# A change to a kernel

A Trainium2 kernel in raw Bass. Each change is traced through the code before it is run; then its result is given, and at the end why.

## The inputs

From the reference program:

~~~python
D_MODEL = 1024
BATCH = 1
SEQ = 256
DEPTH = 2
CHUNK = 64
Q_BLOCK = 128
EPS = 1e-6
NEG_INF = -1e30
GM_WIDTH = 512
GM_GROUPS = 4
GM_CH = GM_WIDTH // GM_GROUPS
GM_SPAN = 128
MLA_HEADS = 4
MLA_Q_RANK = 256
MLA_KV_RANK = 128
MLA_NOPE = 128
MLA_ROPE = 64
MLA_V = 128
ROPE_THETA = 10000.0
DIFF_HEADS = 4
DIFF_HEAD = 64
DIFF_V = 2 * DIFF_HEAD
REL_BUCKETS = 32
REL_MAX_DIST = 128
N_BRANCH = 3
BRANCH_WIDTH = 512
FFN_DENSE = 2816
N_EXPERTS = 8
TOP_K = 2
FFN_EXPERT = 3584
N_DENSE = (DEPTH + 1) // 2
N_MOE = DEPTH // 2
A_COLS = 2 * GM_WIDTH
C_Q_COLS = DIFF_HEADS * 2 * DIFF_HEAD
C_K_COLS = DIFF_HEADS * 2 * DIFF_HEAD
C_V_COLS = DIFF_HEADS * DIFF_V
IN_SIZES = (A_COLS, MLA_Q_RANK, MLA_KV_RANK, MLA_ROPE, C_Q_COLS, C_K_COLS, C_V_COLS)
IN_SPLITS = tuple(int(v) for v in np.cumsum(IN_SIZES)[:-1])
IN_WIDTH = int(sum(IN_SIZES))
kernel_name = 'hybrid_gmlp_mla_diffattn_moe_encoder'
~~~

The reference program's inputs, by name, type and shape:

~~~text
x: float32 [1, 256, 1024]
g_mix: float32 [2, 1024]
w_in: float32 [2, 1024, 3008]
gm_ln_g: float32 [2, 512]
gm_ln_b: float32 [2, 512]
gm_w_s: float32 [2, 4, 128, 128]
gm_b_s: float32 [2, 4, 128]
mla_g_cq: float32 [2, 256]
mla_g_ckv: float32 [2, 128]
mla_w_uq: float32 [2, 256, 768]
mla_w_ukv: float32 [2, 128, 1024]
diff_lq1: float32 [2, 64]
diff_lk1: float32 [2, 64]
diff_lq2: float32 [2, 64]
diff_lk2: float32 [2, 64]
diff_g_sub: float32 [2, 128]
rel_bias: float32 [32, 4]
w_gate: float32 [2, 3, 1024, 1024]
b_gate: float32 [2, 3, 1024]
w_branch: float32 [2, 3, 512, 1024]
w_o: float32 [2, 1024, 1024]
g_ffn: float32 [2, 1024]
ffn_w1: float32 [1, 1024, 2816]
ffn_w3: float32 [1, 1024, 2816]
ffn_w2: float32 [1, 2816, 1024]
moe_router: float32 [1, 1024, 8]
moe_w1: float32 [1, 8, 1024, 3584]
moe_w3: float32 [1, 8, 1024, 3584]
moe_w2: float32 [1, 8, 3584, 1024]
g_final: float32 [1024]
~~~

## The kernel

This version passes the check below. Parts that the changes do not touch are left out, as marked.

~~~python
import math
from contextlib import ExitStack
import concourse.bass as bass
from concourse import mybir
F32 = mybir.dt.float32
F32R = mybir.dt.float32r
I32 = mybir.dt.int32
ALU = mybir.AluOpType
ACT = mybir.ActivationFunctionType
AX = mybir.AxisListType
P = 128
TOKENS, D, DEPTH = 256, 1024, 2
NB = TOKENS // P
KD = D // P
# ... lines 15 to 17 left out
HEADS = 4
GM = 512
QR, KVR, NOPE, ROPE, VD = 256, 128, 128, 64, 128
HD = 64
QC = NOPE + ROPE
CW = QR + KVR + ROPE
FD, FE, NE = 2816, 3584, 8
# ... lines 25 to 28 left out
COLS = 32
TILES = P // COLS
SLOT = P
# ... lines 32 to 35 left out
LIGHT, CAP = PLAN.count("L"), 64
# ... lines 37 to 57 left out
def pair_units(p):
    return pair_width(p) // 256
ORDER = [(p, m, q) for p, m in ((0, 0), (0, 1), (1, 0), (1, 1), (0, 2), (2, 0), (2, 1), (1, 2), (3, 0), (3, 1), (2, 2), (3, 2))
# ... lines 61 to 67 stand in the diff
def first_before(n):
    users = [m for m in range(n) if FIRST[m] == FIRST[n]]
    return users[-1] + 1 if users else 0
def early_after(n):
    ends = [last_unit(G_BRS[1]), group_units(G_GATES[5])[0], last_unit(G_GATES[5]), last_unit(G_GATES[5]),
            last_unit(G_BRS[2]), last_unit(G_BRS[3]), last_unit(G_BRS[4])]
    return (DEPTH - 1) * LAYER0_UNITS + ends[n] + RAW
def loads_before(s, n):
    k = n % RING
    if isinstance(s, int) and s == 0:
        return FIRST[:n].count(FIRST[n])
# ... lines 79 to 90 left out
RING, EHI, EHI_WORK = 14, 4, 3
HI_OF = [n % 4 if n < 36 else (n - 36) % 3 for n in range(UNITS)]
# ... lines 93 to 106 left out
G_ROUTE = R_FFN + KD
# ... lines 108 to 110 left out
T_LOW = T_IOTA + SLOT + 1
# ... lines 112 to 119 left out
MIX_UNITS = 34
G_DQ, G_DK, G_C, G_DV, G_V, G_U = range(6)
G_GATES = [6, 7, 8, 9, 10, 13]
G_BRS = [11, 12, 14, 15, 16, 17]
G_O = 18
# ... lines 125 to 132 stand in the diff
        return [MIX_UNITS - 4 + g - G_O, MIX_UNITS - 2 + g - G_O]
    first = sum(1 if i in G_BRS else 2 for i in range(g))
    return [first] if g in G_BRS else [first, first + 1]
def last_unit(g):
    return group_units(g)[-1]
MIX_USES = (
    [(f"D{i}", i % 4) for i in range(8)]
# ... lines 140 to 147 left out
USES = (
# ... lines 149 to 151 left out
def nth_use(key):
    at = [k for k, _ in USES].index(key)
    bank = USES[at][1]
    return bank, sum(b == bank for _, b in USES[:at + 1])
def lambda_init(layer):
    return 0.8 - 0.6 * math.exp(-0.3 * layer)
def encoder(nc, ins, out):
    ctx = ExitStack()
    with ctx:
        arena_bytes = 211456
        base = -(-nc.sbuf_base // 512) * 512 + 1024
        ctx.enter_context(nc.sbuf_tensor("arena", [P, arena_bytes // 4], F32))
        def at(name, offset, shape, dtype=F32):
            size = 4
            for n in shape[1:]:
                size *= n
            assert offset + size <= arena_bytes, name
            return nc.alloc_sbuf_tensor_at(name, shape, dtype, offset=base + offset)
        place = [0]
        def keep(name, shape, dtype=F32):
            size = 4
            for n in shape[1:]:
                size *= n
            t = at(name, place[0], shape, dtype)
            place[0] += -(-size // 32) * 32
            return t
        X = keep("X", [P, NB, D])
        over_xn = place[0]
        xn = keep("xn", [P, NB, D])
        over_h = place[0]
# ... lines 182 to 187 stand in the diff
        tab = keep("tab", [P, T_W])
        pcol = keep("pcol", [P, ROWS])
        gsub = keep("gsub", [P, DEPTH])
# ... lines 191 to 202 left out
        place[0] = -(-place[0] // 512) * 512
# ... lines 204 to 207 left out
        raw = [w(f"raw{i}", 8192 * i, [P, 4, 512]) for i in range(RAW)]
        wlo = [w(f"wlo{i}", 8192 * i, [P, 4, 512], F32R) for i in range(RAW)]
        whi = [w(f"whi{i}", 8192 * (RAW + i), [P, 4, 512], F32R) for i in range(HI)]
# ... lines 211 to 262 left out
        rsb = xn[:, 0, 0:TOKENS]
# ... lines 264 to 266 left out
        fsil = w("fsil", o, [P, 4, TOKENS])
        fh = w("fh", o + 4096, [P, 4, TOKENS])
        fhi = [w(f"fhi{i}", o + 8192 + 8192 * i, [P, 4, TOKENS], F32R) for i in range(2)]
        flo = [w(f"flo{i}", o + 12288 + 8192 * i, [P, 4, TOKENS], F32R) for i in range(2)]
# ... lines 271 to 277 stand in the diff
        elo = [w(f"elo{i}", a, [P, 2048], F32R) for i, a in enumerate(at_unit)]
        o += 8192 * (RING - 4)
        extra = {f"E{i}": w(f"extra{i}", 8192 * i, [P, 2048]) for i in range(EHI_WORK)}
        extra["E3"] = at("extra3", over_h, [P, 2048])
        extra["H"] = w("extra4", o, [P, 2048])
        hehi = w("hehi", o, [P, KD, SLOT], F32R)
        helo = w("helo", o + 4096, [P, KD, SLOT], F32R)
        gfin = w("gfin", o, [P, D])
# ... lines 286 to 307 left out
        place[0] = work + o
# ... lines 309 to 339 left out
        place[0] = -(-place[0] // 512) * 512
        ealo = keep("ealo", [P, 8, SLOT], F32R)
        he32 = keep("he32", [P, KD, CAP])
        big = [ctx.enter_context(nc.psum_tensor(f"big{i}", [P, 2, 512], F32)) for i in range(2)]
        small = ctx.enter_context(nc.psum_tensor("small", [P, 4, 512], F32))
        def sem(name):
            return ctx.enter_context(nc.semaphore(name))
# ... lines 347 to 359 left out
        raw_in = [sem(f"raw_in{i}") for i in range(RAW)]
        first_in = sem("first_in")
        first_hi = sem("first_hi")
        hi_ready = sem("hi_ready")
        lo_ready = sem("lo_ready")
        unit_done = sem("unit_done")
        filled = [sem(f"filled{i}") for i in range(4)]
        freed = [sem(f"freed{i}") for i in range(4)]
# ... lines 368 to 379 left out
        norm_lo = sem("norm_lo")
        first_block = sem("first_block")
# ... lines 382 to 407 left out
        gate_sum = sem("gate_sum")
        gate_done = [sem(f"gate_done{i}") for i in range(2)]
        br_read = [sem(f"br_read{i}") for i in range(2)]
# ... lines 411 to 416 stand in the diff
        fhi_ready = sem("fhi_ready")
        flo_ready = sem("flo_ready")
        router_in = sem("router_in")
# ... lines 420 to 428 left out
        extra_in = {n: sem(f"extra_in{n}") for n in EXTRAS if FIRST[n] in ("H", "E3")}
# ... lines 430 to 469 left out
        skew = nc.dram_tensor("skew", [P, HEADS * (2 * TOKENS - 1)], F32, kind="Internal")
# ... lines 471 to 474 left out
        def mixer_unit(l, u):
            g = next(g for g in range(MIX_GROUPS) if u in group_units(g))
            j = group_units(g).index(u)
            if g < 6:
                c0 = (DQ0, DK0, C0, DV0, V0, U0)[g]
                cols = CW if g == G_C else 512
                src = w_in[l, 512 * j:512 * j + 512, c0:c0 + cols]
            elif g in G_GATES:
                n, half = divmod(G_GATES.index(g), 2)
                src = w_gate[l, n, 512 * j:512 * j + 512, 512 * half:512 * half + 512]
            elif g in G_BRS:
                n, half = divmod(G_BRS.index(g), 2)
                src = w_branch[l, n, :, 512 * half:512 * half + 512]
            else:
# ... lines 489 to 510 stand in the diff
        def unit_in(engine, s, n):
            if isinstance(s, int) and s == 0 and n in extra_in:
                engine.wait_ge(extra_in[n], 16)
            elif isinstance(s, int) and s == 0 and n in EXTRAS:
                i = int(FIRST[n][1])
                engine.wait_ge(raw_in[i], 16 * (len(range(i, NU, RAW)) + 1))
            else:
                k = FIRST[n] if isinstance(s, int) and s == 0 else n % RING
# ... lines 519 to 523 left out
        def load_first(engine, n):
            src = ins["experts"][0, n, :, :]
# ... lines 526 to 529 left out
            engine.dma_start(raw_unit(0, n)[:, :], src).then_inc(done, 16)
# ... lines 531 to 541 left out
        def turn_tiles(t):
            p, half = divmod(t, 2)
            part = slice(4 * half, 4 * half + 4)
            hi, lo = hidden_tiles(p)
            return hi[:, part, :], lo[:, part, :]
# ... lines 547 to 553 stand in the diff
            return ap.unsqueeze(axis).to_broadcast(shape)
        block = ctx.enter_context(nc.Block())
        @block.sync
        def _(sp):
            for b in range(NB):
                sp.dma_start(X[:, b, :], ins["x"][0, b * P:(b + 1) * P, :]).then_inc(x_in[b], 16)
            for u in range(NU):
                src, kt, cols = units[u]
                if u == 3:
                    sp.dma_start(tab[:, P:T_W], ins["table"][:, P:T_W]).then_inc(tab_in, 16)
                if u >= RAW:
                    sp.wait_ge(unit_done, u - RAW + 1)
                if u == 0:
# ... lines 567 to 573 stand in the diff
                    if n == 2:
                        sp.wait_ge(br_read[0], 3 * (DEPTH - 1) + 1)
                    elif n == 6:
                        sp.wait_ge(br_read[1], 3 * (DEPTH - 1) + 2)
                    load_first(sp, n)
            for n in range(FIRST_EARLY, UNITS):
                if n == 7:
                    sp.wait_ge(unit_done, group_end(DEPTH - 1, G_BRS[5]))
                elif n == 8:
                    sp.wait_ge(br_read[1], 3 * DEPTH)
                elif n == 9:
                    sp.wait_ge(merged_ready, 4 * DEPTH)
                    sp.wait_ge(freed[3], nth_use((DEPTH - 1, "MT3"))[1])
                elif n == 11:
                    sp.wait_ge(unit_done, NU - 2)
                elif n == 14:
                    sp.wait_ge(unit_done, NU - 1)
                elif n == 16:
                    sp.wait_ge(unit_done, NU)
                elif n == 18:
                    sp.wait_ge(route_pe, 1)
                elif n > 18:
                    sp.wait_ge(eunit_done, first_before(n))
                load_first(sp, n)
            def load_expert(s, e):
                for n in range(UNITS):
                    sp.wait_ge(eunit_done, UNITS * s + (n - RING + 1))
                    src = ins["experts"][bass.ds(e, 1), n, :, :].rearrange("e p n -> p (e n)")
# ... lines 602 to 615 left out
        def _(pool):
            pool.dma_start(rb[:, :], ins["rel_bias"]).then_inc(rel_in, 16)
            pool.dma_start(onehot[:, :], ins["onehot"]).then_inc(rel_in, 16)
            def gate_bias(l):
                bank, n = nth_use((l, "CT1"))
                for i in range(6):
# ... lines 622 to 627 left out
                    part = slice(512 * (i % 2), 512 * (i % 2) + 512)
# ... lines 629 to 640 left out
            for i, name in enumerate(("diff_lq1", "diff_lk1", "diff_lq2", "diff_lk2")):
                src = ins[name].rearrange("(a l) d -> a (l d)", a=1).to_broadcast([P, DEPTH * HD])
# ... lines 643 to 693 left out
        def flat2(ap):
            return ap.rearrange("p a n -> p (a n)")
        @block.scalar
        def _(act):
            split = [0]
            def split_to(n):
                while split[0] <= min(n, NU - 1):
                    u = split[0]
                    _, kt, cols = units[u]
                    act.wait_ge(raw_in[u % RAW], 16 * (u // RAW + 1))
                    if u >= HI:
                        act.wait_ge(unit_done, u - HI + 1)
                    act.activation(whi[u % HI][:, 0:kt, 0:cols], raw[u % RAW][:, 0:kt, 0:cols],
                                   ACT.Copy).then_inc(hi_ready, 1)
                    split[0] += 1
            def turned_hi(n, gain, half):
                for k in range(4 * half, 4 * half + 4):
                    act.wait_ge(norm_turned, 4 * n + k // 2 + 1)
                    act.activation(hhi[:, k, :], norm_place(n, k), ACT.Copy,
                                   scale=pcol[:, gain + k:gain + k + 1]).then_inc(norm_hi, 1)
            def squares_of(n):
                for half in range(2):
                    for b in range(NB if n else 1):
                        if n:
                            act.wait_ge(x_ready, 4 * n - 4 + 2 * half + b + 1)
                        part = slice(512 * half, 512 * half + 512)
# ... lines 720 to 722 left out
            def deviation(n):
                act.wait_ge(var_ready, n + 1)
                act.activation(nsd[:, n, :], nvar[:, n, :], ACT.Sqrt, scale=1.0 / D, bias=eps[:, :]).then_inc(sd_ready, 1)
            def norm(n, gain, u):
                if n == 0:
# ... lines 728 to 733 left out
                    act.activation(whi[0][:, 0:2, :], raw[0][:, 0:2, :], ACT.Copy).then_inc(first_hi, 1)
                    deviation(n)
                    act.wait_ge(raw_in[0], 16)
                    act.activation(whi[0][:, 2:4, :], raw[0][:, 2:4, :], ACT.Copy).then_inc(hi_ready, 1)
# ... lines 738 to 746 left out
            def copy_small(l, use, dst, cols=512):
                bank, n = nth_use((l, use))
                act.wait_ge(filled[bank], n)
                act.activation(dst, small[:, bank, 0:cols], ACT.Copy).then_inc(freed[bank], 1)
            def round_small(l, use, dst, ready, scale=1.0):
                bank, n = nth_use((l, use))
                act.wait_ge(filled[bank], n)
                act.activation(dst, small[:, bank, :], ACT.Copy, scale=scale).then_inc(ready, 1)
            def gate(l, i):
                n, half = divmod(i, 2)
                part = gates[n][:, :, 512 * half:512 * half + 512]
                act.wait_ge(gate_sum, 6 * l + i + 1)
                act.activation(part, part, ACT.Tanh, scale=0.5).then_inc(gate_done[G_GATES[i] % 2], 1)
            def mixer(l):
                u0 = l * LAYER0_UNITS
                norm(2 * l, R_MIX + KD * l, u0)
                split_to(u0 + 4)
                act.wait_ge(unit_done, group_end(l, G_DQ))
                act.activation(flat2(qdT[:, :, :]), flat2(big[0][:, :, :]), ACT.Copy).then_inc(qd_ready, 1)
                split_to(u0 + 8)
                act.wait_ge(unit_done, group_end(l, G_C))
# ... lines 768 to 778 left out
                act.wait_ge(unit_done, group_end(l, G_V))
# ... lines 780 to 836 left out
                for j in range(2):
                    bank, n = nth_use((l, f"AV{j}"))
                    act.wait_ge(freed[bank], n)
# ... lines 840 to 850 left out
                round_small(l, "PV1", flat2(bhi[1][:, 2:4, :]), bh_ready[1])
# ... lines 852 to 854 left out
                round_small(l, "DT0", flat2(bhi[2][:, 0:2, :]), bh_ready[2], gsub[:, l:l + 1])
                round_small(l, "DT1", flat2(bhi[2][:, 2:4, :]), bh_ready[2], gsub[:, l:l + 1])
                gate(l, 5)
                for half in range(2):
                    split_to(u0 + 31 + half)
                    for k in (2 * half, 2 * half + 1):
                        round_small(l, f"MT{k}", flat2(hhi[:, 2 * k:2 * k + 2, :]), mhi_ready, 0.5)
                split_to(u0 + MIX_UNITS)
            def dense():
# ... lines 864 to 876 stand in the diff
            act.wait_ge(eps_ready, 1)
            mixer(0)
            dense()
            mixer(1)
            def unit_hi(s, n):
# ... lines 882 to 890 left out
                if n == 0:
                    act.activation(ehi[0][:, 0:1024], eraw[0][:, 0:1024], ACT.Copy).then_inc(ehi_begun, 1)
                    act.activation(ehi[0][:, 1024:2048], eraw[0][:, 1024:2048], ACT.Copy).then_inc(ehi_ready, 1)
                    return
                act.activation(ehi[HI_OF[n]][:, :], eraw[n % RING][:, :], ACT.Copy).then_inc(ehi_ready, 1)
# ... lines 896 to 916 left out
            def turned(s, t):
                act.wait_ge(hid_turned, HE * wides_before(s) + t + 1)
                hi, _ = turn_tiles(t)
# ... lines 920 to 1025 left out
        def _(dve):
            steps = [0]
            def own(ins):
                steps[0] += 1
                ins.then_inc(dve_step, 1)
                dve.wait_ge(dve_step, steps[0])
            split = [0]
            def split_to(n):
                while split[0] <= min(n, NU - 1):
                    u = split[0]
                    _, kt, cols = units[u]
                    dve.wait_ge(hi_ready, u + 1)
                    dve.tensor_tensor(wlo[u % RAW][:, 0:kt, 0:cols], raw[u % RAW][:, 0:kt, 0:cols],
                                      whi[u % HI][:, 0:kt, 0:cols].bitcast(F32), ALU.subtract).then_inc(lo_ready, 1)
                    split[0] += 1
# ... lines 1041 to 1056 left out
            def norm(n, gain, u):
                if n == 0:
                    dve.wait_ge(x_in[1], 16)
                    for half in range(2):
                        part = slice(512 * half, 512 * half + 512)
# ... lines 1062 to 1077 left out
            def wait_filled(l, use):
                bank, n = nth_use((l, use))
                dve.wait_ge(filled[bank], n)
                return bank
            def rest_small(l, use, dst, hi, hi_sem, hi_count, scale=1.0):
                bank = wait_filled(l, use)
                dve.wait_ge(hi_sem, hi_count)
                dve.scalar_tensor_tensor(dst, small[:, bank, :], scale, hi.bitcast(F32), ALU.mult,
                                         ALU.subtract).then_inc(freed[bank], 1)
            def negated_max(scores, dst, c, keys):
                return dve.tensor_reduce(dst, scores[:, :, c:c + keys], AX.X, ALU.max, negate=True)
            def rope(x1, x2, cos, sin, t1, t2, out1, out2):
                dve.tensor_tensor(t1, x1, cos, ALU.mult)
                own(dve.tensor_tensor(t2, x2, sin, ALU.mult))
                own(dve.tensor_tensor(out1, t1, t2, ALU.subtract))
# ... lines 1093 to 1098 left out
            def diff_scores(l, j):
                for i in range(4 * j, 4 * j + 4):
                    bank = wait_filled(l, f"D{i}")
# ... lines 1102 to 1104 left out
                    d.then_inc(freed[bank], 1)
                dve.wait_ge(freed[3], nth_use((l, f"D{4 * j + 3}"))[1])
# ... lines 1107 to 1109 left out
            def unit_lo(s, n):
                dve.wait_ge(ehi_ready, UNITS * wides_before(s) + n + 1)
                dve.tensor_tensor(elo[n % RING][:, :], eraw[n % RING][:, :],
                                  ehi[HI_OF[n]][:, :].bitcast(F32), ALU.subtract).then_inc(elo_ready, 1)
# ... lines 1114 to 1121 left out
            def mixer(l):
                u0 = l * LAYER0_UNITS
                norm(2 * l, R_MIX + KD * l, u0)
                if l == 0:
# ... lines 1126 to 1133 left out
                    for i in range(DEPTH):
                        for j in range(2):
                            part = slice(HD * i, HD * i + HD)
# ... lines 1137 to 1258 left out
                def values(j):
                    bank = wait_filled(l, f"AV{j}")
                    dve.tensor_copy(od[:, 2 * j:2 * j + 2, :, :].rearrange("p h b n -> p (h b n)"),
                                    small[:, bank, :]).then_inc(freed[bank], 1)
                def branch(i):
# ... lines 1264 to 1266 left out
                    dve.wait_ge(unit_done, group_end(l, g))
# ... lines 1268 to 1271 left out
                    part = slice(512 * half, 512 * half + 512)
                    dst = merged[:, :, part] if n == 0 else term[:, :, :]
                    if i > 2:
                        dve.wait_ge(merged_ready, 4 * l + i - 2)
                    dve.scalar_tensor_tensor(dst, gates[n][:, :, part], 1.0, big[pr][:, :, :],
                                             ALU.add, ALU.mult).then_inc(br_read[pr], 1)
                    if n:
                        dve.wait_ge(br_read[pr], 3 * l + reads)
                        dve.tensor_tensor(merged[:, :, part], merged[:, :, part], term[:, :, :],
                                          ALU.add).then_inc(merged_ready, 1)
                gate(l, 4)
                def merged_rest(half):
                    for k in (2 * half, 2 * half + 1):
                        rest_small(l, f"MT{k}", flat2(hlo[:, 2 * k:2 * k + 2, :]), flat2(hhi[:, 2 * k:2 * k + 2, :]),
                                   mhi_ready, 4 * l + k + 1, 0.5)
                split_to(u0 + 24)
                values(0)
                split_to(u0 + 25)
                branch(0)
                values(1)
                dve.wait_ge(odss, l + 1)
# ... lines 1293 to 1296 left out
                dve.tensor_tensor(o3, o3, bc(st[:, 7, :], 2, [P, NB * HEADS, P]), ALU.mult).then_inc(odn_ready, 1)
                rest_small(l, "PV0", flat2(blo[1][:, 0:2, :]), flat2(bhi[1][:, 0:2, :]), bh_ready[1], 2 * l + 1)
# ... lines 1299 to 1314 left out
                split_to(u0 + MIX_UNITS)
                if l:
                    dve.memset(ones[:, :], 1.0)
                    dve.memset(qE[:, :, :, EXTRA:EXTRA + 1], 0.0)
                    dve.memset(cur[:, :], float(LOOP + 1))
                    dve.memset(meta[:, 0:1], 0.0)
                    dve.memset(room[:, 0:1], float(CAP))
# ... lines 1322 to 1328 stand in the diff
                    dve.tensor_tensor(part, part, big[g % 2][:, b, :], ALU.add).then_inc(x_ready, 1)
                def tokens_taken(b, ks):
                    dve.wait_ge(norm_turned, 12 + 2 * b + 2)
                    for k in ks:
                        dve.tensor_scalar(hT[:, k, P * b:P * b + P], turned_place(b, k), pcol[:, G_ROUTE + k:G_ROUTE + k + 1],
                                          None, ALU.mult).then_inc(xt_dve, 1)
                if l == 0:
                    for i, g in enumerate((G_O, G_O + 1)):
# ... lines 1337 to 1340 left out
                else:
                    add(0, G_O)
                    add(0, G_O + 1)
                    add(1, G_O)
                    tokens_taken(0, range(4, KD))
                    add(1, G_O + 1)
                    tokens_taken(1, (4, 6))
            def dense():
                norm(1, R_FFN, MIX_UNITS)
# ... lines 1350 to 1377 stand in the diff
                        part = X[:, b, 512 * half:512 * half + 512]
                        dve.scalar_tensor_tensor(part, small[:, 2 * b + half, :], nrs[:, 1, b:b + 1], part,
                                                 ALU.mult, ALU.add).then_inc(x_ready, 1)
# ... lines 1381 to 1391 left out
            dve.tensor_copy(lgT[:, :], big[0][:, 0, 0:TOKENS]).then_inc(route_dve, 1)
            dve.wait_ge(route_pe, 2)
            own(dve.tensor_copy(lg[:, :, :], small[:, 1, 0:NB * NE].rearrange("p (b e) -> p b e", b=NB)))
            low = bc(tab[:, T_LOW:T_LOW + NE * NE].rearrange("p (e f) -> p e f", e=NE), 1, [P, NB, NE, NE])
# ... lines 1396 to 1647 left out
        def _(pe):
            ident = tab[:, T_ID:T_ID + P]
            def with_high(o, sh, sl, mh, start, **kw):
                pe.matmul(o, sh, mh, start=start, stop=False, **kw)
                return pe.matmul(o, sl, mh, start=False, stop=False, **kw)
            def with_low(o, sh, ml, stop, **kw):
                return pe.matmul(o, sh, ml, start=False, stop=stop, **kw)
            def token_unit(u, outs, ahi, alo, k0, first, last, tell=False, between=None, late=None):
                _, kt, cols = units[u]
                def high(b):
                    for k in range(kt):
                        with_high(outs[b][:, 0:cols], ahi[:, k0 + k, b * P:b * P + P], alo[:, k0 + k, b * P:b * P + P],
                                  whi[u % HI][:, k, 0:cols], first and k == 0)
                def low(b):
                    for k in range(kt):
                        i = with_low(outs[b][:, 0:cols], ahi[:, k0 + k, b * P:b * P + P], wlo[u % RAW][:, k, 0:cols],
                                     last and k == kt - 1)
                    return i
                pe.wait_ge(hi_ready, u + 1)
                high(0)
                if tell:
                    if between is not None:
                        between()
                    pe.wait_ge(lo_ready, u + 1)
                    low(0).then_inc(first_block, 1)
                    high(1)
                    if late is not None:
                        late()
                else:
                    high(1)
                    if between is not None:
                        between()
                    pe.wait_ge(lo_ready, u + 1)
                    low(0)
                i = low(1)
                i.then_inc(unit_done, 1)
            def feature_unit(u, pr, ahi, alo, k0, first, last, lows=None, between=None):
                _, kt, cols = units[u]
                def place(n):
                    return big[pr][:, n // 2, 256 * (n % 2):256 * (n % 2) + 256]
                for part in ((0, 2), (2, kt)) if u == 0 else ((0, kt),):
                    if part[1] < kt:
                        pe.wait_ge(first_hi, 1)
                    else:
                        pe.wait_ge(hi_ready, u + 1)
                    for n in range(cols // P):
                        for k in range(*part):
                            if lows is not None and n == 0:
                                pe.wait_ge(norm_lo, lows + k + 1)
                            w_of = whi[u % HI][:, k, n * P:n * P + P]
                            start = first and k == 0 and n % 2 == 0
                            pe.matmul(place(n), w_of, ahi[:, k0 + k, :], start=start, stop=False, skip_group_check=True)
                            pe.matmul(place(n), w_of, alo[:, k0 + k, :], start=False, stop=False, skip_group_check=True)
                if between is not None:
                    between()
                pe.wait_ge(lo_ready, u + 1)
                for n in range(cols // P):
                    for k in range(kt):
                        i = pe.matmul(place(n), wlo[u % RAW][:, k, n * P:n * P + P], ahi[:, k0 + k, :], start=False,
                                      stop=last and k == kt - 1, skip_group_check=True)
                i.then_inc(unit_done, 1)
# ... lines 1709 to 1737 left out
            def half_turned(n, half):
                for b in range(NB):
                    pe.wait_ge(x_ready, 4 * n - 4 + 2 * half + b + 1)
                    for k in range(4 * half, 4 * half + 4):
                        i = turn(norm_place(n, k)[:, P * b:P * b + P], X[:, b, k * P:k * P + P])
                        if b and k % 2:
                            i.then_inc(norm_turned, 1)
            def scale_turned(n):
                pe.wait_ge(rs_ready, n + 1)
                for b in range(NB):
                    i = turn(small[:, 3, P * b:P * b + P], nrs[:, n, b:b + 1].to_broadcast([P, P]))
                i.then_inc(rsb_made, 1)
# ... lines 1750 to 1803 left out
            def mixer(l):
# ... lines 1805 to 1941 left out
                for j in range(2):
                    for g in (G_O, G_O + 1):
                        if not j:
                            pe.wait_ge(br_read[g % 2], 3 * l + 3)
                        if not j and g == G_O + 1:
                            merged_turned(1)
                        wait_out(l, f"MT{2 * j}", f"MT{2 * j + 1}")
                        between, late = None, None
                        if j and g == G_O + 1:
                            between = (lambda: first_features(0)) if l else (lambda: half_turned(1, 0))
                            late = rest_turned if l else None
# ... lines 1953 to 1977 stand in the diff
            pe.wait_ge(ident_in, 16)
            mixer(0)
            dense()
            mixer(1)
            pe.wait_ge(router_in, 16)
            logits(0, range(KD))
            logits(1, range(4))
            tokens_turned(1, (range(4, KD),))
            logits(1, range(4, KD)).then_inc(route_pe, 1)
# ... lines 1987 to 2000 left out
            def spread(s, b, final):
# ... lines 2002 to 2009 left out
                for half in range(2):
                    rows, cols = slice(0, SLOT), slice(512 * half, 512 * half + 512)
                    if is_light(s):
                        rows, cols = slice(CAP * half, CAP * half + CAP), slice(0, 512)
# ... lines 2014 to 2058 left out
            def between(s, n, final=False):
                if n in SPREAD and not (isinstance(s, int) and s == 0):
                    spread(s - 1, SPREAD.index(n), final)
                if n == GATHERED and not final:
                    gather(s + 1, CAP if is_light(s + 1) else SLOT)
# ... lines 2064 to 2084 left out
                    def high(half, k):
                        t = tiles * q + k
                        cols = slice(512 * half, 512 * half + 512)
                        return with_high(out[0:SLOT, half, :], xhi[:, t, :], xlo[:, t, :], hi[:, k, cols], t == first_t)
                    def low(half, k):
                        t = tiles * q + k
                        cols = slice(512 * half, 512 * half + 512)
                        return with_low(out[0:SLOT, half, :], xhi[:, t, :], lo[:, k, cols], t == last_t)
# ... lines 2093 to 2221 left out
COLUMNS = ("g_mix", "g_ffn", "mla_g_cq", "mla_g_ckv", "diff_g_sub", "gm_b_s")
# ... lines 2223 to 2245 left out
    rows = np.concatenate([np.reshape(inputs[name], (-1, P)) for name in COLUMNS])
# ... lines 2247 to 2258 left out
~~~

## The check

Each version is built for the chip and then run in the instruction-level simulator with its race detector on. The run must end, and the outputs must be finite and agree with the reference within bounds. A version can fail by a data race, a semaphore race, a deadlock, NaN or inf, wrong values, a read of memory that it has not written, or a refusal by the build. The simulator fills memory that was never written with NaN and refuses most reads of bytes that still belong to an earlier tile.

## Change 1, to the kernel above

~~~diff
--- before.py
+++ after.py
@@ -61,7 +61,7 @@
          for q in range(pair_units(p))]
 UNITS = len(ORDER)
 assert UNITS == 42 and pair_width(PAIRS - 1) == 512
-FIRST = [4, 5, 6, 7, "H", 8, 9, 10, 11, 12, 13, "E0", "E1", 0, 1, "E2", 2, 3, "E3",
+FIRST = [4, 5, 6, 7, "H", 8, 9, 10, 11, 12, 13, "E1", "E2", 0, 1, 2, 3, "E0", "E3",
          4, 5, 6, 7, 8, 9, 10, 11, 12] + list(range(14))
 assert len(FIRST) == UNITS
 FIRST_EARLY, EXTRAS = 7, [n for n, k in enumerate(FIRST) if isinstance(k, str)]
@@ -125,8 +125,10 @@
 MIX_GROUPS = 20
 BR_READS = [(1, 1), (0, 1), (0, 2), (1, 2), (0, 3), (1, 3)]
 RAW, HI = 4, 3
-FSTEPS = -(-FD // 512)
-FFN_UNITS = 6 * FSTEPS
+FW = 256
+FSTEPS = FD // FW
+assert FSTEPS * FW == FD
+FFN_UNITS = 3 * FSTEPS
 LAYER0_UNITS = MIX_UNITS + FFN_UNITS
 def group_units(g):
     if g >= G_O:
@@ -182,6 +184,7 @@
         hhi = keep("hhi", [P, KD, TOKENS], F32R)
         hlo = keep("hlo", [P, KD, TOKENS], F32R)
         hT = at("hT", over_h, [P, KD, TOKENS])
+        hboth = at("hboth", over_h, [P, 2, KD, TOKENS], F32R)
         over_mask = place[0]
         bmask = keep("bmask", [P, HEADS, SCORE])
         mmask = keep("mmask", [P, SCORE])
@@ -271,7 +274,7 @@
         ehi = [w(f"ehi{i}", 8192 * i, [P, 2048], F32R) for i in range(EHI_WORK)]
         ehi.append(at("ehi3", over_h, [P, 2048], F32R))
         o = 8192 * (RAW + HI)
-        at_unit = [8192 * (EHI_WORK + i) for i in (3, 1, 0, 2)]
+        at_unit = [8192 * (EHI_WORK + i) for i in (3, 0, 1, 2)]
         at_unit += [o + 8192 * i for i in (3, 6, 0, 7, 4, 1, 5, 2, 8, 9)]
         assert len(at_unit) == RING and at_unit[0] + 8192 == o
         eraw = [w(f"eraw{i}", a, [P, 2048]) for i, a in enumerate(at_unit)]
@@ -411,6 +414,7 @@
         merged_ready = sem("merged_ready")
         mhi_ready = sem("mhi_ready")
         rsb_made = sem("rsb_made")
+        part_copied = sem("part_copied")
         fz_ready = sem("fz_ready")
         fsil_ready = sem("fsil_ready")
         fh_ready = sem("fh_ready")
@@ -489,22 +493,21 @@
                 half = g - G_O
                 src = w_o[l, 512 * j:512 * j + 512, 512 * half:512 * half + 512]
             return src.rearrange("(k p) n -> p k n", p=P)
-        def ffn_width(f):
-            return min(512, FD - 512 * f)
         def ffn_unit(f, m):
-            wd = ffn_width(f)
-            if m < 4:
-                src = ins["ffn_w1" if m < 2 else "ffn_w3"]
-                src = src[0, 512 * (m % 2):512 * (m % 2) + 512, 512 * f:512 * f + wd]
+            if m < 2:
+                src = ins["ffn_w3" if m else "ffn_w1"][0, :, FW * f:FW * f + FW]
             else:
-                src = ins["ffn_w2"][0, 512 * f:512 * f + wd, 512 * (m - 4):512 * (m - 4) + 512]
+                src = ins["ffn_w2"][0, FW * f:FW * f + FW, :]
             return src.rearrange("(k p) n -> p k n", p=P)
+        def dense_view(t, m):
+            flat = t[:, :, :].rearrange("p a n -> p (a n)")
+            return flat.rearrange("p (k n) -> p k n", n=FW if m < 2 else D)
         units = [(mixer_unit(0, u), 4, CW if u in (4, 5) else 512) for u in range(MIX_UNITS)]
         for f in range(FSTEPS + 1):
             if f < FSTEPS:
-                units += [(ffn_unit(f, m), 4, ffn_width(f)) for m in range(4)]
+                units += [(ffn_unit(f, m), 4, 512) for m in range(2)]
             if f:
-                units += [(ffn_unit(f - 1, m), ffn_width(f - 1) // P, 512) for m in (4, 5)]
+                units += [(ffn_unit(f - 1, 2), 4, 512)]
         assert len(units) == LAYER0_UNITS
         units += [(mixer_unit(1, u), 4, CW if u in (4, 5) else 512) for u in range(MIX_UNITS)]
         NU = len(units)
@@ -547,7 +550,15 @@
         def turn_bank(t):
             return 3 if t % 2 or t == HE - 1 else 2
         def ffn_base(f):
-            return MIX_UNITS + (6 * f - 2 if f else 0)
+            return MIX_UNITS + (3 * f - 1 if f else 0)
+        def dense_part(u):
+            for f in range(FSTEPS + 1):
+                for m in range(2 if f < FSTEPS else 0):
+                    if u == ffn_base(f) + m:
+                        return m
+                if f and u == ffn_base(f) + (2 if f < FSTEPS else 0):
+                    return 2
+            return None
         def group_end(l, g):
             return l * LAYER0_UNITS + last_unit(g) + 1
         def bc(ap, axis, shape):
@@ -567,7 +578,9 @@
                     sp.dma_start(raw[0][:, 0:2, :], src[:, 0:2, :]).then_inc(first_in, 16)
                     sp.dma_start(raw[0][:, 2:4, :], src[:, 2:4, :]).then_inc(raw_in[0], 16)
                     continue
-                sp.dma_start(raw[u % RAW][:, 0:kt, 0:cols], src).then_inc(raw_in[u % RAW], 16)
+                part = dense_part(u)
+                place = raw[u % RAW][:, 0:kt, 0:cols] if part is None else dense_view(raw[u % RAW], part)
+                sp.dma_start(place, src).then_inc(raw_in[u % RAW], 16)
                 for n in range(FIRST_EARLY):
                     if early_after(n) != u:
                         continue
@@ -864,13 +877,18 @@
                 norm(1, R_FFN, MIX_UNITS)
                 for f in range(FSTEPS):
                     b = ffn_base(f)
-                    nt = ffn_width(f) // P
-                    split_to(b + 4)
+                    split_to(b + 2)
+                    act.wait_ge(unit_done, b + 1)
+                    act.activation(fsil[:, 0:2, :], big[0][:, :, 0:TOKENS], ACT.Copy).then_inc(part_copied, 1)
                     act.wait_ge(fz_ready, f + 1)
-                    act.activation(fsil[:, 0:nt, :], fsil[:, 0:nt, :], ACT.Silu).then_inc(fsil_ready, 1)
-                    split_to(b + 6)
+                    act.activation(fsil[:, 0:2, :], fsil[:, 0:2, :], ACT.Silu).then_inc(fsil_ready, 1)
+                    split_to(b + 3)
+                    act.wait_ge(unit_done, b + 2)
+                    if f:
+                        act.wait_ge(flo_ready, f)
+                    act.activation(fh[:, 0:2, :], big[1][:, :, 0:TOKENS], ACT.Copy).then_inc(part_copied, 1)
                     act.wait_ge(fh_ready, f + 1)
-                    act.activation(fhi[f % 2][:, 0:nt, :], fh[:, 0:nt, :], ACT.Copy).then_inc(fhi_ready, 1)
+                    act.activation(fhi[f % 2][:, 0:2, :], fh[:, 0:2, :], ACT.Copy).then_inc(fhi_ready, 1)
                 split_to(LAYER0_UNITS)
             act.dma_start(tab[:, T_ID:T_ID + P], ins["table"][:, T_ID:T_ID + P]).then_inc(ident_in, 16)
             act.dma_start(pcol[:, :], ins["columns"]).then_inc(cols_in, 16)
@@ -1322,7 +1340,7 @@
                     dve.memset(room[:, NE:NM], float(CAP + SLOT))
                 def add(b, g):
                     if b == 0:
-                        dve.wait_ge(first_block, 4 * l + g - G_O + 1)
+                        dve.wait_ge(first_block, 5 * l + g - G_O + 1)
                     else:
                         dve.wait_ge(unit_done, group_end(l, g))
                     part = X[:, b, 512 * (g - G_O):512 * (g - G_O) + 512]
@@ -1350,28 +1368,25 @@
                 scale_taken(1)
                 for f in range(FSTEPS):
                     b = ffn_base(f)
-                    nt = ffn_width(f) // P
-                    n = nt * TOKENS
+                    split_to(b + 2)
+                    dve.wait_ge(part_copied, 2 * f + 1)
+                    own(dve.tensor_tensor(fsil[:, 0:2, :], fsil[:, 0:2, :], big[0][:, :, TOKENS:2 * TOKENS], ALU.add))
+                    dve.tensor_tensor(fsil[:, 0:2, :], fsil[:, 0:2, :], bc(rsb, 1, [P, 2, TOKENS]), ALU.mult).then_inc(fz_ready, 1)
                     split_to(b + 3)
-                    dve.wait_ge(unit_done, b + 2)
-                    dve.tensor_tensor(fsil[:, 0:nt, :], flat2(big[0][:, :, :])[:, 0:n].rearrange("p (t n) -> p t n", t=nt),
-                                      bc(rsb, 1, [P, nt, TOKENS]), ALU.mult).then_inc(fz_ready, 1)
-                    split_to(b + 5)
-                    dve.wait_ge(unit_done, b + 4)
+                    dve.wait_ge(part_copied, 2 * f + 2)
+                    own(dve.tensor_tensor(fh[:, 0:2, :], fh[:, 0:2, :], big[1][:, :, TOKENS:2 * TOKENS], ALU.add))
                     dve.wait_ge(fsil_ready, f + 1)
-                    dve.tensor_tensor(flat2(fh[:, 0:nt, :]), flat2(fsil[:, 0:nt, :]), flat2(big[1][:, :, :])[:, 0:n],
-                                      ALU.mult).then_inc(fh_ready, 1)
-                    split_to(b + 6)
+                    dve.tensor_tensor(fh[:, 0:2, :], fh[:, 0:2, :], fsil[:, 0:2, :], ALU.mult).then_inc(fh_ready, 1)
                     dve.wait_ge(fhi_ready, f + 1)
-                    dve.tensor_tensor(flo[f % 2][:, 0:nt, :], fh[:, 0:nt, :], fhi[f % 2][:, 0:nt, :].bitcast(F32),
+                    dve.tensor_tensor(flo[f % 2][:, 0:2, :], fh[:, 0:2, :], fhi[f % 2][:, 0:2, :].bitcast(F32),
                                       ALU.subtract).then_inc(flo_ready, 1)
                 split_to(LAYER0_UNITS - 1)
                 for half in range(2):
                     for b in range(NB):
-                        if b == 0:
-                            dve.wait_ge(first_block, 2 + half + 1)
+                        if half and b:
+                            dve.wait_ge(unit_done, LAYER0_UNITS)
                         else:
-                            dve.wait_ge(unit_done, LAYER0_UNITS - 1 + half)
+                            dve.wait_ge(first_block, 2 + 2 * half + b + 1)
                         if half and b:
                             turned_lo(2, R_MIX + KD, 0)
                             split_to(LAYER0_UNITS)
@@ -1953,25 +1968,73 @@
                         token_unit(l * LAYER0_UNITS + group_units(g)[j], [big[g % 2][:, b, :] for b in range(NB)],
                                    hhi, hlo, 4 * j, j == 0, j == 1, tell=bool(j), between=between, late=late)
             def dense():
-                for f in range(FSTEPS + 1):
-                    if f < FSTEPS:
-                        b = ffn_base(f)
-                        for m in range(2):
-                            if f:
-                                pe.wait_ge((fz_ready, fh_ready)[m], f)
-                            first = f == 0 and m == 0
-                            for j in range(2):
-                                feature_unit(b + 2 * m + j, m, hhi, hlo, 4 * j, j == 0, j == 1, KD + 4 * j if first else None,
-                                             (lambda: half_turned(1, 1)) if first and j == 0 else None)
-                            if first:
-                                scale_turned(1)
-                    if f:
+                early, late = range(KD // 2), range(KD // 2, KD)
+                def high(u, m, ks, lows=None):
+                    pe.wait_ge(hi_ready, u + 1)
+                    weights = dense_view(whi[u % HI], m)
+                    for n in range(FW // P):
+                        for k in ks:
+                            if lows is not None and n == 0:
+                                pe.wait_ge(norm_lo, lows + k + 1)
+                            pe.matmul(big[m][:, n, :].rearrange("p (h t) -> p h t", h=2), weights[:, k, n * P:n * P + P],
+                                      hboth[:, :, k, :], start=k == 0, stop=False, skip_group_check=True)
+                def low(u, m, ks):
+                    pe.wait_ge(lo_ready, u + 1)
+                    weights = dense_view(wlo[u % RAW], m)
+                    for n in range(FW // P):
+                        for k in ks:
+                            i = pe.matmul(big[m][:, n, 0:TOKENS], weights[:, k, n * P:n * P + P], hhi[:, k, :], start=False,
+                                          stop=k == KD - 1, skip_group_check=True)
+                    return i
+                def rows(u, f, half, b, between=None):
+                    out = small[:, 2 * b + half, :]
+                    cols, tokens = slice(512 * half, 512 * half + 512), slice(b * P, b * P + P)
+                    hi, lo = dense_view(whi[u % HI], 2), dense_view(wlo[u % RAW], 2)
+                    pe.wait_ge(hi_ready, u + 1)
+                    for k in range(FW // P):
+                        with_high(out, fhi[f % 2][:, k, tokens], flo[f % 2][:, k, tokens], hi[:, k, cols], f == 0 and k == 0)
+                    if between is not None:
+                        between()
+                    pe.wait_ge(lo_ready, u + 1)
+                    for k in range(FW // P):
+                        i = with_low(out, fhi[f % 2][:, k, tokens], lo[:, k, cols], f == FSTEPS - 1 and k == FW // P - 1)
+                    return i
+                u = ffn_base(0)
+                high(u, 0, early, KD)
+                half_turned(1, 1)
+                low(u, 0, early)
+                high(u + 1, 1, early)
+                low(u + 1, 1, early)
+                high(u, 0, late, KD)
+                low(u, 0, late).then_inc(unit_done, 1)
+                scale_turned(1)
+                high(u + 1, 1, late)
+                low(u + 1, 1, late).then_inc(unit_done, 1)
+                for f in range(1, FSTEPS):
+                    u = ffn_base(f)
+                    pe.wait_ge(fz_ready, f)
+                    high(u, 0, range(KD))
+                    low(u, 0, range(KD)).then_inc(unit_done, 1)
+                    pe.wait_ge(fh_ready, f)
+                    high(u + 1, 1, range(KD))
+                    low(u + 1, 1, range(KD)).then_inc(unit_done, 1)
+                    if f < FSTEPS - 1:
                         pe.wait_ge(flo_ready, f)
                         for half in range(2):
-                            u = (ffn_base(f) + 4 if f < FSTEPS else LAYER0_UNITS - 2) + half
-                            token_unit(u, [small[:, 2 * b2 + half, :] for b2 in range(NB)],
-                                       fhi[(f - 1) % 2], flo[(f - 1) % 2], 0, f == 1, f == FSTEPS, tell=f == FSTEPS,
-                                       between=(lambda: half_turned(2, 0)) if f == FSTEPS and half else None)
+                            for b in range(NB):
+                                i = rows(u + 2, f - 1, half, b)
+                        i.then_inc(unit_done, 1)
+                for half in range(2):
+                    for f in (FSTEPS - 2, FSTEPS - 1):
+                        u = LAYER0_UNITS - FSTEPS + f
+                        pe.wait_ge(flo_ready, f + 1)
+                        for b in range(NB):
+                            turns = half and b and f == FSTEPS - 2
+                            i = rows(u, f, half, b, (lambda: half_turned(2, 0)) if turns else None)
+                            if f == FSTEPS - 1 and not (half and b):
+                                i.then_inc(first_block, 1)
+                        if half:
+                            i.then_inc(unit_done, 1)
             pe.wait_ge(cold_ready, 1)
             for _ in range(3):
                 pe.matmul(small[:, 2, :], cold[:, 0:P], cold[:, :], start=True, stop=True)
~~~

### Trace

1. Hunks in order.
- `FIRST`: E0 moves to n=17, E1 to n=11, E2 to n=12; slots 0 to 3 go to n=13 to 16.
- Constants: `FW=256`, `FSTEPS=11`, `FFN_UNITS=33`, so `LAYER0_UNITS=67` and `NU=101` (was 70 and 104).
- `hboth`: a view over `hhi` and `hlo`.
- `at_unit`: slots 1 and 2 move.
- Semaphore `part_copied`.
- `ffn_unit`, `dense_view`, `units`: three full 2048-element units per step.
- `ffn_base`, `dense_part`, and the SP load through a view.
- ScalarE dense: copies from `big[0]` and `big[1]` into `fsil` and `fh`.
- VectorE: `first_block` becomes `5 * l`; a new dense body and tail.
- TensorE: new `dense()` with `high`, `low`, `rows`.

2. Does the late expert loading still match the freed buffers? The last units are 97 (raw1, whi1), 98 (raw2, whi2), 99 (raw3, whi0), 100 (raw0, whi1). n=11 waits `NU - 2` = 99, so units through 98 are done: E1 (raw1), E2 (raw2) and slot 0 at 8192·6 (whi2) are free. n=14 waits 100: slot 1 at 8192·3 (raw3) and slot 2 at 8192·4 (whi0) belong to unit 99. n=16 waits 101: slot 3 (whi1) and E0 (raw0) belong to unit 100. Every placement matches its wait. `FIRST` has 19+9+14 = 42 entries. The waits for E0, E1 and E2 use `len(range(i, NU, RAW)) + 1`: 27 loads for raw0 and 26 for the other two, which follows the new NU.

3. E0 lies where `ehi[0]` lies. For the following step, raw unit 0 is loaded only at `eunit_done` 42+0-14+1 = 29, after n=17 and n=18. A split that has its raw unit therefore comes after E0's reader. Slot 2 is reloaded at n=30 after `first_before` = 16, its user being n=15. The lines of `unit_hi` with its waits are left out.

4. Unit numbering: 34,35; then 36,37,38; 39,40,41; up to 63,64,65; then 66. `ffn_base(1)=36`, `ffn_base(10)=63`, `ffn_base(11)=66`. `dense_part(38)` is 2, `dense_part(66)` is 2, `dense_part(67)` is None. w1 gives [128,8,256] and w2 gives [128,2,1024]; both are 2048 elements, and the splits cover 4x512 of the same bytes. Shapes agree.

5. `hboth` [P,2,8,256] at `over_h`: `hhi` takes 8192 bytes and `hlo` follows at once, so index 0 is `hhi` and index 1 is `hlo`. The moving operand [P,2,256] has 512 columns, and the output is one bank, `big[m][:, n, :]`. Its first 256 columns get hi·hhi, the rest hi·hlo; `low` adds lo·hhi to the first. The same three products as before, summed later by VectorE.

6. Accumulation flags. `start=k == 0` comes once per bank n. The late `high` does not start again, so the early sum stays. Columns 256:512 never get `stop=True`. The Trainium skill (PSUM) says last_mm has no observable effect, and the calls carry `skip_group_check=True`. What the simulator's group check does beyond that is not shown, a small open risk.

7. Can the first two units deadlock? TensorE: `high(34, early)`, `half_turned(1, 1)`, `low(34)`, `high(35, early)`, `low(35)`, then the late halves. It needs `lo_ready` 36 before the late `norm_lo` waits. The old order also needed 36 before `scale_turned`, so VectorE makes both before `scale_taken`. New is that unit 34 finishes only after `norm_lo` 16. A split of unit 37 inside `norm` ahead of the late half would need unit_done 35 and lock. Splits of 35 and 36 need only 33 and 34. The `norm` bodies are left out; the following `split_to(b + 2)` fits a small lead.

8. Does `high(35)` hit `big[1]` too early? Its last mixer reads precede `x_ready` 4, which `half_turned(1, 1)` waits for. If `norm_place(1, 4..7)` lay in `big[1]`, the early matmuls would overwrite turned values. That mapping is left out. The first half cannot be in `big`, since both pairs are in use there, and eight 256-column places fill exactly the four small banks. No printed line shows a clash. `scale_turned` writes `small[3]` after `high(u, 0, late, KD)` has waited for all eight `norm_lo` counts, so a turn stored there has been read.

9. Trip f=0: both engines split to 36 (needs unit_done 34). ScalarE waits 35, copies `big[0]`, `part_copied`=1. VectorE adds the upper columns after that wait, uses `own`, multiplies by `rsb`, `fz_ready`=1. ScalarE applies Silu and splits 37 (unit_done 35). It waits 36, copies `big[1]`, `part_copied`=2. VectorE adds, waits `fsil_ready` 1, multiplies, `fh_ready`=1; ScalarE makes `fhi`, VectorE `flo`. The two engines' PSUM reads are in sequence, so no bank collision. Each VectorE instruction has at most one PSUM input, a legal operand.

10. Trip f=1: TensorE waits `fz_ready` 1 before `big[0]` and `fh_ready` 1 before `big[1]`, each after both readers. `rows(38, 0)` needs `flo_ready` 1, hi 39 and lo 39; both engines reach `split_to(38)` at the top of f=1. ScalarE overwrites `fh` only after `act.wait_ge(flo_ready, f)`. It overwrites `fsil` after the previous trip's `fh_ready` wait, past VectorE's last read of it. `fhi[f % 2]` is rewritten after unit b+1, which follows the rows that read f-2. At f=10, splitting 65 needs unit_done 63, and 66 needs 64; TensorE reaches both without them.

11. The first write of `fsil` and `fh` is now ScalarE's. It follows unit_done 35 or 36, which carries TensorE's waits for `x_ready` 4 and `norm_lo` 16, hence VectorE's mixer work. What else aliases those bytes is left out.

12. Tail. Half 0: rows(65) and rows(66) into banks 0 and 2, giving `first_block` 3 and 4. Half 1: banks 1 and 3, with 5 on b=0; unit_done reaches 66 after f=9 and 67 after f=10, in unit order. VectorE waits 3, 4, 5, then `unit_done` 67. Layer 1's `add` waits 5+1 and 5+2, after two mixer and three dense counts: exact. `half_turned(2, 0)` waits `x_ready` 5 and 6, which need only first_block 3 and 4, so there is no cycle. Both big pairs were released by `flo_ready` 11, and banks 0 and 2 by those reads.

13. ScalarE's `split_to(67)` needs raw 67 (unit_done 64) and unit_done 65. Unit 64 supplies 65 before the tail. Units 65 and 66 keep slots raw1, raw2, whi2 and whi0; unit 67 uses raw3 and whi1. Nothing is overwritten.

14. Arithmetic: `rsb` scales only the gate, and `nrs` scales the rows at the end, as before. `small` starts each bank once, at f=0, k=0, and the f=10 rows end it.

15. Forecast: no fault follows from the printed lines. The riskiest new access is VectorE's read of the upper half of `big` beside ScalarE's read; `dve.wait_ge(part_copied, 2 * f + 1)` and TensorE's `fz_ready` wait close it. The remaining doubt is the unseen `norm` splits and `norm_place`. A pass is expected.

Verdict before the run: it passes the check (chance of passing: 80 in 100).

### Result

The version read memory that it had not written, or went out of bounds.

~~~text
RuntimeError: Attempt to read data for sbuf tensor hboth_54 (id: 12) accessed memory that's potentially conflicting with
  - hhi_51 (line 171, 
~~~

## Trying a fix

The message refuses a read through `hboth_54`, because its bytes potentially conflict with `hhi_51`, allocated at line 171; the rest is cut off. The added line `hboth = at("hboth", over_h, ...)` makes a separate tensor over the bytes of `hhi` and `hlo`. ScalarE writes `hhi` in `turned_hi`, and the rests go to `hlo`; nothing printed writes `hboth`. The new `high` then reads `hboth[:, :, k, :]` as its moving operand, so it reads bytes that still belong to the other tensors. Sound addresses and waits do not change that ownership. A repair must let writer and reader use one tensor. Making `hhi` and `hlo` slices of a kept `hboth` does so for every use, printed or not, and keeps the 512-column operand. `dense_view` already slices the tensor that was written.

~~~diff
--- before.py
+++ after.py
@@ -182,8 +182,8 @@
         xn = keep("xn", [P, NB, D])
         over_h = place[0]
-        hhi = keep("hhi", [P, KD, TOKENS], F32R)
-        hlo = keep("hlo", [P, KD, TOKENS], F32R)
+        hboth = keep("hboth", [P, 2, KD, TOKENS], F32R)
+        hhi = hboth[:, 0, :, :]
+        hlo = hboth[:, 1, :, :]
         hT = at("hT", over_h, [P, KD, TOKENS])
-        hboth = at("hboth", over_h, [P, 2, KD, TOKENS], F32R)
         over_mask = place[0]
         bmask = keep("bmask", [P, HEADS, SCORE])
~~~

Writes and reads now go through `hboth`, so ownership agrees. The kept size is 2·8·256·4 = 16384 bytes, the former sum, and every later offset stays. The slices have the old three-dimensional shape, and printed uses only index them further. Risks are a left-out use that needs a tensor rather than a view, a race check that treats the two-part operand as one span, and faults the refusal hid, such as the unseen `norm_place`. A pass is likelier than not. Chance of passing: 80 in 100.

The patched version passed the check.

The run confirms that reads and writes through one `hboth` are accepted and that no other fault lay behind. The addresses, operands and waits are as before, so the program does the same and only the check is quiet; no overlap and no part of the change is given up. Left-out uses took the slices too, and no other place needs mending. The patched version was not run on a chip.

## Why change 1 failed

The deciding rule is in the check: most reads of bytes that still belong to another tensor are refused, however they are ordered, this one among them. Before the change, `feature_unit` read `ahi` and `alo` as `hhi` and `hlo`, the names under which the values had been written.

A chip has no tensor names. Each half is 8·256·4 = 8192 bytes, a multiple of 32, so `hlo` follows `hhi` directly. The operand's middle step is 2048 elements inside one partition, and the Trainium skill (SBUF) says that later dims step along the partition. The chip would therefore read the intended bytes, in the failing version as in the patched one. Only the checker objects to this read; chip behaviour was not run.

The trace in hindsight. Step 5 went wrong. From "`hlo` follows at once, so index 0 is `hhi` and index 1 is `hlo`" it went on to addresses and shapes. It took equal addresses for a legal alias and never asked who writes those bytes under the name `hboth`. In the printed code that name occurs once as an allocation and once as a matmul operand, with no write.

By contrast, `dense_view` in step 4 only rearranges the same tensor, so it was not exposed to this rule.

Step 15 therefore ranked the wrong access as riskiest; the `big` read is ordered by `part_copied`. Its "no fault follows from the printed lines" does not hold, since the printed lines show `hboth` read and never written. The pass of the patched version bears out steps 6 and 7 in the simulator: neither the missing `stop=True` nor the `norm` splits failed. Step 8's claim that the turned places fill the four small banks remains inference, since `norm_place` is left out.

To carry over. When a change adds a second named tensor at an address that other tensors own, check before each of its reads that all the bytes read were written under the new name and do not belong to another tensor again; for most reads, matching bytes and semaphores do not satisfy this checker. A slice or rearrange of one allocation keeps the owner.
